# A change to a kernel

A Trainium2 kernel in raw Bass. Each change is traced through the code before it is run; then its result is given, and at the end why.

## The inputs

From the reference program:

~~~python
D_MODEL = 1024
BATCH = 1
SEQ = 128
DEPTH = 2
DEC_BATCH = 1
DEC_SEQ = 512
PAST_LEN = 128
GRID_W = 64
HEAD_DIM = 64
H_A = 4
H_B = 8
H_C = 8
KV_C = 2
NA_KH = 8
NA_KW = 16
ROPE_THETA = 10000.0
N_EXPERTS = 16
N_GROUPS = 4
EXPERTS_PER_GROUP = N_EXPERTS // N_GROUPS
TOP_K = 2
D_EXPERT = 256
Q_BLOCK = 128
N_BRANCH = 3
BRANCH_W = H_B * HEAD_DIM
LN_EPS = 1e-5
RMS_EPS = 1e-6
IN_SPLITS = (2 * H_A * HEAD_DIM, 2 * H_A * HEAD_DIM, H_A * 2 * HEAD_DIM,
             H_B * HEAD_DIM, H_B * HEAD_DIM, H_B * HEAD_DIM,
             H_C * HEAD_DIM, KV_C * HEAD_DIM, KV_C * HEAD_DIM)
V_PIECES = (2, 5, 8)
kernel_name = 'hybrid_diffusion_parallel_mixer_step'
~~~

The reference program's inputs, by name, type and shape:

~~~text
x_prompt: float32 [1, 128, 1024]
x_sample: float32 [1, 512, 1024]
c: float32 [1, 1024]
cache_a_k: float32 [1, 2, 128, 2, 4, 64]
cache_a_v: float32 [1, 2, 128, 4, 128]
cache_b_k: float32 [1, 2, 128, 8, 64]
cache_b_v: float32 [1, 2, 128, 8, 64]
cache_c_k: float32 [1, 2, 128, 2, 64]
cache_c_v: float32 [1, 2, 128, 2, 64]
c_ctx: float32 [1024]
w_mod: float32 [2, 1024, 6144]
b_mod: float32 [2, 6144]
w_in: float32 [2, 1024, 3840]
w_gate: float32 [2, 1024, 3072]
b_gate: float32 [2, 3072]
lam: float32 [2, 4, 64]
a_subln: float32 [2, 128]
rpb: float32 [2, 8, 15, 31]
c_qnorm: float32 [2, 64]
c_knorm: float32 [2, 64]
w_br: float32 [2, 3, 512, 1024]
w_o: float32 [2, 1024, 1024]
ln_g: float32 [2, 2, 1024]
ln_b: float32 [2, 2, 1024]
w_router: float32 [1024, 16]
router_bias: float32 [16]
moe_w1: float32 [2, 16, 1024, 256]
moe_w3: float32 [2, 16, 1024, 256]
moe_w2: float32 [2, 16, 256, 1024]
~~~

## The kernel

This version passes the check below. Parts that the changes do not touch are left out, as marked.

~~~python
import math
import numpy as np
import concourse.bass as bass
from concourse import mybir
from contextlib import ExitStack
D = 1024
KB = D // 128
DEPTH = 2
LAT = 4
NT = LAT + 1
CTX = LAT
TOK = NT * 128
LTOK = LAT * 128
HD = 64
NE = 16
# ... lines 16 to 53 left out
NB = NE + 1
# ... lines 55 to 113 left out
def build_kernel(nc, A, OUT):
    f32, bf16, u32, i32 = mybir.dt.float32, mybir.dt.bfloat16, mybir.dt.uint32, mybir.dt.int32
    ALU, ACT, AX = mybir.AluOpType, mybir.ActivationFunctionType, mybir.AxisListType
    ctx = ExitStack()
    def sb(name, shape):
        return ctx.enter_context(nc.sbuf_tensor(name, shape, f32))
    sems = []
    def sem(name):
        s = ctx.enter_context(nc.semaphore(name))
        sems.append(s)
        return s
    with ctx:
# ... lines 126 to 151 left out
        idx = ctx.enter_context(nc.sbuf_tensor("idx", [128, NE + 1], u32))
        yrow = ctx.enter_context(nc.sbuf_tensor("yrow", [128, 2, NT], u32))
        ovi = ctx.enter_context(nc.sbuf_tensor("ovi", [128, EXTRA + 1], i32))
        small_i = sb("small_i", [128, 2])
# ... lines 156 to 163 left out
        def area(start, size):
            return R[:, start:start + size]
# ... lines 166 to 181 left out
        squares = area(9728, 1024).rearrange("p (s n) -> p s n", s=2)
        gain_cos = area(11264, 512).rearrange("p (w t d) -> p w t d", w=2, t=LAT)
# ... lines 184 to 190 stand in the diff
        yg = area(10240, 512)
        h2 = area(13824, 2048).rearrange("p (s n) -> p s n", s=2)
        SH = area(15872, 2048).rearrange("p (v n) -> p v n", v=2)
        SC = area(24064, 2048).rearrange("p (v n) -> p v n", v=2)
        route = area(11264, 20 * NT * NE).rearrange("p (a t e) -> p a t e", a=20, t=NT)
# ... lines 196 to 198 left out
        G2 = area(15872, 2048).rearrange("p (v n) -> p v n", v=2)
        zf = zT[:].rearrange("p k t -> p (k t)")
        xg = zf[:, 0:3072].rearrange("p (s n) -> p s n", s=3)
        xgT = zf[:, 3072:5120].rearrange("p (s k t) -> p s k t", s=2, k=KB)
        ysb = area(0, 2048).rearrange("p (s n) -> p s n", s=2)
# ... lines 204 to 209 stand in the diff
        rowsF = area(0, 2048).rearrange("p (a n) -> p a n", a=2)
        def flat(bank, n):
            return ps[:, bank:bank + 2, :].rearrange("p b n -> p (b n)")[:, 0:n]
# ... lines 213 to 238 left out
        pe_rt, pe_h, pe_e = sem("router_ready"), sem("hidden_ready"), sem("expert_ready")
        v_chain = sem("dve_chain")
# ... lines 241 to 243 left out
        mrow_out = sem("mod_rows_stored")
        g1_in, g_in, g2_in = sem("first_gate_loaded"), sem("modulation_rows_loaded"), sem("second_gate_loaded")
# ... lines 246 to 253 stand in the diff
        v_rinv, v_prow, v_oev, v_anorm = sem("rinv_ready"), sem("probs_normed"), sem("o_kept"), sem("diff_out_normed")
# ... lines 255 to 260 stand in the diff
        v_gain, g_x = sem("gain_applied"), sem("offset_added")
        v_lam, v_x = sem("lambda_dots"), sem("x_final")
# ... lines 263 to 269 left out
            def step(self, ins, s, wait=True):
                ins.then_inc(s, 1)
                self.n[s.num] = self.n.get(s.num, 0) + 1
                if wait:
                    self.eng.wait_ge(s, self.n[s.num])
# ... lines 275 to 281 left out
        QU = [i for i, (br, c, t) in enumerate(PU) if CHUNK_TYPE[c] != "v"]
        def by_dve(c, t):
            return c in (6, 7) or (c in (0, 1) and t < LAT)
        DU = [i for i, (br, c, t) in enumerate(PU) if by_dve(c, t)]
        AU = [i for i, (br, c, t) in enumerate(PU) if not by_dve(c, t) or c in (6, 7)]
# ... lines 287 to 306 left out
        def chunk_banks(c):
            br, kind, i, n = c
# ... lines 309 to 362 left out
        def mod_columns(ch, src):
            cols = modcol[:].rearrange("p (j b) v -> p j b v", b=4)
            biased = bmod[:, 0:16].rearrange("p (j b) -> p j b", b=4).unsqueeze(3).to_broadcast([128, STRIPS, 4, 2])
            ch.step(nc.vector.tensor_tensor(cols, src.rearrange("p (b j v) -> p j b v", b=4, v=2), biased, ALU.add), v_chain)
            shift, scale = modcol[:, 0:KB, :], modcol[:, KB:2 * KB, :]
            ch.step(nc.vector.tensor_scalar(scale, scale, 1.0, None, ALU.add), v_chain)
            term = small[:, 40:56].rearrange("p (k v) -> p k v", v=2)
            gain, offset = (lncol[:, a, :].unsqueeze(2).to_broadcast([128, KB, 2]) for a in range(2))
            ch.step(nc.vector.tensor_tensor(term, scale, offset, ALU.mult), v_chain)
            ch.step(nc.vector.tensor_tensor(shift, shift, term, ALU.add), v_chain)
            ch.step(nc.vector.tensor_tensor(scale, scale, gain, ALU.mult), v_mod)
        y_all = A["y_rows"].rearrange("b p n -> (b p) n")
        def fetch_outputs(pool, t):
            for k, Y in enumerate((Y1, Y2)):
                pool.indirect_dma_start(out=Y[:, t, :], out_offset=None, in_=y_all,
                                        in_offset=bass.IndirectOffsetOnAxis(ap=yrow[:, k, t:t + 1], axis=0)).then_inc(yt_in[t], 16)
        def fetch_and_scale(pool, ch):
            for t in range(4):
                fetch_outputs(pool, t)
            scale_power(pool, ch, 0)
# ... lines 383 to 400 stand in the diff
            pieces, n_pieces = STREAM[layer], len(STREAM[layer])
            last_layer = layer + 1 == DEPTH
            tail_slots = [slot_of(layer, i) for i in range(n_pieces - 3, n_pieces)]
            with nc.Block() as block:
                @block.sync
                def _(sp):
                    if layer == 0:
                        sp.dma_start(cs[:], A["cs"]).then_inc(cs_in, 16)
                        sp.dma_start(sel[:], A["sel"]).then_inc(sel_in, 16)
# ... lines 410 to 414 left out
                    def load(i, lay, at):
                        s = slot_of(layer, i)
                        sp.dma_start(ring[:, s, :], A["wall"][lay, at]).then_inc(full[s], 16)
                    if layer:
                        for t in range(NT):
                            sp.wait_ge(yt_in[t], 32)
# ... lines 421 to 438 left out
                def _(pool):
                    ch = Chain(pool)
                    if layer == 0:
                        ch.step(nc.gpsimd.memset(half[:], -0.5), g_half)
                        pool.wait_ge(pe_mod, 1)
                        pool.dma_start(zf[:, 0:256 + 2 * NT], A["counting"]).then_inc(count_in, 16)
                        for n, t in names:
                            pool.dma_start(t[:], A[n]).then_inc(consts_in, 16)
# ... lines 447 to 451 left out
                    def load_bias(b):
                        pool.dma_start(WB[:], A["bias"][layer, 2 * b:2 * b + 2].rearrange("s p r u -> p s r u")).then_inc(bias_in, 16)
# ... lines 454 to 463 left out
                    for br in range(3):
# ... lines 465 to 467 left out
                        elif layer:
                            for t in range(NT):
                                pool.wait_ge(a_n, t + 1)
                            pool.dma_start(A["x_state"].rearrange("t p n -> p t n"), x[:]).then_inc(x_out, 16)
                        pool.dma_start(KT[:, 0:ns, 640:768], A["cache_kT"][layer, br][:, 0:ns, :]).then_inc(cache_k_in, 16)
                        pool.dma_start(V[:, 5, 0:vw], A["cache_v"][layer, br][:, 0:vw]).then_inc(cache_v_in, 16)
# ... lines 474 to 482 left out
                        for c in CHUNKS[br]:
# ... lines 484 to 502 left out
                            if typ in ("v", "kv"):
                                pool.wait_ge(a_copy, AU.index(i) + 1)
                                pool.dma_start(OUT[("av", "bv", "cv")[br]][layer], V[:, CTX, 0:vw]).then_inc(new_v_out, 16)
# ... lines 506 to 517 left out
                    pool.dma_start(rows[:], A["rows"][layer]).then_inc(rows_in, 16)
                    pool.wait_ge(mrow_out, 16 * 2 * STRIPS)
                    def spread(dst, q, s):
                        for v in range(2):
                            pool.dma_start(dst[:, v, :], A["mrows"][v, q].partition_broadcast(128)).then_inc(s, 16)
                    spread(G1, 0, g1_in)
                    spread(SH, 1, g_in)
                    spread(SC, 2, g_in)
                    if not last_layer:
                        pool.wait_ge(v_z, 3 * KB)
                        pool.dma_start(par[:], A["par"][layer + 1]).then_inc(next_par_in, 16)
                    for t in range(NT):
                        pool.wait_ge(v_lnv, (NT if layer else 0) + t + 1)
                        ch.step(nc.gpsimd.tensor_tensor(lnst[:, t, 15:16], small[:, 32 + t:33 + t], half[:, 0:1], ALU.pow), g_rs)
                    def gather(e, s):
                        pool.indirect_dma_start(out=xg[:, s, :], out_offset=None, in_=A["h_rows"],
# ... lines 534 to 546 stand in the diff
                    pool.wait_ge(rows_in, 16)
                    if layer == 0:
# ... lines 549 to 556 left out
                    pool.wait_ge(g2_in, 32)
                    for s in range(3):
                        pool.wait_ge(xg_in[s], 16 * len(range(s, NB, 3)))
                    pool.dma_reset(all_sems)
                @block.tensor
                def _(pe):
                    piece, owed, waited = [0], [0], set()
                    by_pe = [i for i in range(n_pieces) if not summed_by_dve(layer, i)]
                    def take(kind, j=0):
                        i = by_pe[piece[0] + j]
                        assert pieces[i][1][0] == kind, (pieces[i], kind)
# ... lines 568 to 849 left out
                    def transpose_h2(t):
                        pe.wait_ge(v_h2, t + 1)
# ... lines 852 to 904 left out
                    last.then_inc(pe_rank, 1)
                    def fill_slots(e):
# ... lines 907 to 911 left out
                        last.then_inc(pe_idx, 1)
                    def transpose_tokens(e):
                        pe.wait_ge(xg_in[e % 3], 16 * (e // 3 + 1))
                        if e:
                            pe.wait_ge(a_xg, e)
# ... lines 917 to 919 left out
                        last.then_inc(pe_xg, 1)
# ... lines 921 to 925 left out
                                          xgT[:, e % 2, k, :], k == 0, k == KB - 1, frees=k < KB - 1)
                        return last
# ... lines 928 to 934 stand in the diff
                                last = mm(ps[:, 4 + n, :], he[:, e % 2, m, :], w[:, m, 512 * n:512 * n + 512], m == 0, m == 1, frees=False)
                        last.then_inc(pe_e, 1)
# ... lines 937 to 939 left out
                    for e in range(NB):
                        pe.wait_ge(a_xg, e + 1)
# ... lines 942 to 944 left out
                        if e + 1 < NB:
# ... lines 946 to 954 left out
                        if e + 3 < NB:
                            fill_slots(e + 3)
                    expert_out(NB - 1, take("w2"))
# ... lines 958 to 960 left out
                def _(act):
# ... lines 962 to 975 left out
                    def store_mod(g):
                        for j in range(STRIPS):
                            q, half_row = divmod(STRIPS * (g - 1) + j, 2)
                            act.dma_start(A["mrows"][:, q, 512 * half_row:512 * half_row + 512], modraw[32 * j:32 * j + 2, :]).then_inc(mrow_out, 16)
                        n_stored[0] += 1
                    def modulate(t):
                        v = int(t == CTX)
                        for k in range(KB // 2 if layer else KB):
# ... lines 984 to 988 left out
                            ch.step(nc.scalar.activation(hT[:, k, 128 * t:128 * t + 128], src, ACT.Identity, scale=modcol[:, KB + k, v:v + 1],
                                                         bias=modcol[:, k, v:v + 1]), a_hT)
                    def norm_tile(t):
                        act.wait_ge(v_nmr, t + 1)
                        ch.step(nc.scalar.activation(x[:, t, :], x[:, t, :], ACT.Identity, scale=lnst[:, t, 15:16], bias=lnst[:, t, 14:15]), a_n)
                    if layer == 0:
                        act.dma_start(ident[:], A["ident"]).then_inc(ident_in, 16)
                        for t in range(NT):
                            act.dma_start(x[:, t, :], A["x"][t]).then_inc(xt_in[t], 16)
                        act.dma_start(par[:], A["par"][0]).then_inc(par_in, 16)
                        act.wait_ge(cs_in, 16)
                        ch.step(nc.scalar.activation(cexp, cs[:], ACT.Exp, scale=-1.0), a_cs)
                        for t in range(NT):
                            act.wait_ge(pe_xT, 2 * t + 2)
                            ch.step(nc.scalar.copy(hT[:, :, 128 * t:128 * t + 128], flat(4 * (t % 2), 1024).rearrange("p (k n) -> p k n", k=KB)), a_raw)
                        keep_mod(6)
                        act.wait_ge(v_mod, 1)
                        modulate(CTX)
# ... lines 1007 to 1014 stand in the diff
                        if q >= 2:
                            act.wait_ge(pe_tp, q - 1)
# ... lines 1017 to 1019 left out
                    def keep_unit(q):
# ... lines 1021 to 1024 left out
                        if CHUNK_TYPE[c] == "q":
                            ch.step(nc.scalar.activation(QT[:, :, 128 * t:128 * t + 128], src, ACT.Copy, scale=HD ** -0.5), a_qk)
                        else:
                            ch.step(nc.scalar.copy(KT[:, 0:nb, 128 * t:128 * t + 128], src), a_qk)
                    def project(br):
                        for c in CHUNKS[br]:
# ... lines 1031 to 1038 stand in the diff
                                    act.wait_ge(pe_acc, i + 1)
                                    if br == 2:
                                        q = QU.index(i)
# ... lines 1042 to 1044 left out
                                        ch.step(nc.scalar.activation(squares[:, q % 2, 0:n], ps[:, bank_of(i), 0:n], ACT.Square), a_raw_c)
                                        ins = nc.scalar.copy(raw[:, q % 2, 0:n], ps[:, bank_of(i), 0:n])
# ... lines 1047 to 1052 left out
                                    elif CHUNK_TYPE[c] in ("v", "kv"):
                                        if t == CTX and br:
# ... lines 1055 to 1060 left out
                                    if c != 6:
                                        ch.step(nc.scalar.copy(dst, src), a_copy)
# ... lines 1063 to 1077 left out
                    def gates(br, hs):
                        for h in hs:
# ... lines 1080 to 1087 left out
                            ch.step(nc.scalar.activation(sg[br][:, m, 320 * part:320 * part + 320], ps[:, 6 + part, 0:320], ACT.Tanh,
                                                         scale=0.5, bias=bgate[:, 8 * br + m:8 * br + m + 1]), a_sg)
# ... lines 1090 to 1132 left out
                    for br in range(3):
                        project(br)
                        attend(br)
                        if layer == 0 and br == 0:
                            for lo in range(NE + 1, NE + EXTRA, 4):
                                n = min(4, NE + EXTRA - lo)
                                act.dma_start(A["y_rows"][lo:lo + n], A["x"][0:n]).then_inc(y_init, 16)
                    def keep_h2(t):
                        act.wait_ge(v_h2, t + 1)
                        act.dma_start(A["h_rows"][128 * t:128 * t + 128, :], h2[:, t % 2, :]).then_inc(h_out[t % 2], 16)
                        act.wait_ge(pe_hT, t + 1)
                        ch.step(nc.scalar.copy(hT[:, :, 128 * t:128 * t + 128], flat(6, 1024).rearrange("p (k t) -> p k t", k=KB)), a_h2T)
                    act.wait_ge(v_z, 3 * KB)
                    for t in range(NT):
                        act.dma_start(x[:, t, :], (A["x_state"] if layer else A["x"])[t]).then_inc(xt_in[t], 16)
# ... lines 1148 to 1150 left out
                    ch.step(nc.scalar.activation(route[:, 0].rearrange("p t e -> p (t e)"), ps[:, 5, 0:NT * NE], ACT.Exp, scale=-1.0), a_rt)
                    if not last_layer:
                        keep_mod(1)
                    def keep_tokens(e):
                        act.wait_ge(pe_xg, e + 1)
# ... lines 1156 to 1178 stand in the diff
                def _(dve):
                    ch = Chain(dve)
                    V_ = nc.vector
                    def lambdas():
# ... lines 1183 to 1185 left out
                        ch.step(V_.reduce_sum(small[:, 0:2], lp, axis=AX.X), v_lam)
# ... lines 1187 to 1191 left out
                    def negated_mean(t):
                        dve.wait_ge(g_rs, t + 1)
                        ch.step(V_.tensor_scalar(lnst[:, t, 14:15], lnst[:, t, 12:13], lnst[:, t, 15:16], -1.0, ALU.mult, ALU.mult), v_nmr)
                    def modulate_half(t):
                        v = int(t == CTX)
# ... lines 1197 to 1219 left out
                        dve.wait_ge(consts_in, 16 * len(names))
                    else:
# ... lines 1222 to 1228 stand in the diff
                                add_outputs(ch, t)
                            if t:
                                modulate_half(t - 1)
                    def rope(dst, src, cos, sin, nh, s):
                        c = cos.unsqueeze(1).to_broadcast([128, nh, HD])
# ... lines 1234 to 1237 left out
                        for a in range(2):
                            sa = sn[:, :, a].unsqueeze(1).to_broadcast([128, nh, HD // 2])
                            ch.step(V_.tensor_tensor(tb[:, :, :, a], sp2[:, :, :, 1 - a], sa, ALU.mult), v_chain)
                        ch.step(V_.tensor_tensor(dst, dst, tb.rearrange("p h i b -> p h (i b)"), ALU.add), s)
                    def gain_tables():
                        for n, w in enumerate((qnw, knw)):
                            ch.step(V_.tensor_tensor(gain_cos[:, n], cosT[:], w.unsqueeze(1).to_broadcast([128, LAT, HD]), ALU.mult), v_chain)
                            w2 = w.rearrange("p (i b) -> p i b", b=2)
                            s2, g2 = (a.rearrange("p t (i b) -> p t i b", b=2) for a in (sinT[:], gain_sin[:, n]))
                            for a in range(2):
                                ch.step(V_.tensor_tensor(g2[:, :, :, a], s2[:, :, :, a],
                                                         w2[:, :, 1 - a].unsqueeze(1).to_broadcast([128, LAT, HD // 2]), ALU.mult), v_chain)
                    def mean_squares(n, w):
                        ch.step(V_.tensor_tensor(tmpB[:, 0:n * w], tmpA[:, 0:n * w], tmpA[:, 0:n * w], ALU.mult), v_chain)
                        ch.step(V_.reduce_sum(small[:, 0:n], tmpB[:, 0:n * w].rearrange("p (h d) -> p h d", h=n), axis=AX.X), v_chain)
# ... lines 1253 to 1477 left out
                    def op2(dst, a, b, op):
                        ch.step(V_.tensor_tensor(dst, a, b, op), v_chain)
                    def wide(a, n):
                        return a.to_broadcast([128, NT, n])
                    score, selv, m_, val, one, two = (plane(k) for k in range(6))
# ... lines 1483 to 1487 left out
                    T = [tiny(k) for k in range(8)]
# ... lines 1489 to 1495 left out
                    def first_best(dst, v, idx, n, tmp, top):
# ... lines 1497 to 1500 left out
                        op2(dst, tmp, wide(top, n), ALU.is_equal)
                    top = T[7][:, :, 0:1]
                    first_best(T[0], T[4], eidx[:, NE - 4:NE], 4, T[1], top)
                    ch.step(V_.tensor_scalar(T[1], T[0], -FAR, FAR, ALU.mult, ALU.add), v_chain)
                    m4 = m_.rearrange("p t (g e) -> p t g e", g=4)
                    op2(m4, grp, T[1].unsqueeze(3).to_broadcast([128, NT, 4, 4]), ALU.add)
                    first_best(one, m_, eidx[:], NE, val, top)
                    ch.step(V_.scalar_tensor_tensor(m_, one, 3 * FAR, m_, ALU.mult, ALU.add), v_chain)
                    first_best(two, m_, eidx[:], NE, val, top)
                    both, w_, rank1, rk1, er = (plane(k) for k in (6, 7, 8, 9, 11))
                    ch.step(V_.tensor_tensor(selbf[:], one, two, ALU.add), v_rt)
                    op2(both, one, two, ALU.add)
                    dve.wait_ge(pe_rank, 1)
                    rank = ps[:, 4, 0:NT * NE].rearrange("p (t e) -> p t e", t=NT)
                    ch.step(V_.scalar_tensor_tensor(rk1, rank, 1.0, both, ALU.add, ALU.mult), v_chain)
                    def slot_onehot(e):
                        if e >= 2:
                            dve.wait_ge(pe_idx, e - 1)
                        if e == NE:
                            further_ranks(ch, 0)
                            ch.step(V_.tensor_tensor(hot[:, e % 2], route[:, 13, :, 0:1].to_broadcast([128, NT, 128]),
                                                     iota1[:].unsqueeze(1).to_broadcast([128, NT, 128]), ALU.is_equal), v_hot)
                            return
                        ch.step(V_.tensor_tensor(hot[:, e % 2], rk1[:, :, e:e + 1].to_broadcast([128, NT, 128]),
                                                 iota1[:].unsqueeze(1).to_broadcast([128, NT, 128]), ALU.is_equal), v_hot)
                    def slot_tokens(e):
# ... lines 1527 to 1532 stand in the diff
                    slot_tokens(1)
                    slot_onehot(2)
                    slot_tokens(2)
                    slot_onehot(3)
# ... lines 1537 to 1543 stand in the diff
                    ch.step(V_.tensor_scalar(rank1, rank, 1.0, None, ALU.add), v_rank)
                    nb = BLOCKS - 1
                    ch.step(V_.tensor_scalar(thr[:, 0:nb], iota1[:, 0:nb], 128.0, 1.0, ALU.mult, ALU.add), v_chain)
                    op2(flag.rearrange("p (e b) -> p e b", b=nb), n_e.unsqueeze(2).to_broadcast([128, NE, nb]),
                        thr[:, 0:nb].unsqueeze(1).to_broadcast([128, NE, nb]), ALU.is_gt)
# ... lines 1549 to 1556 left out
                    op2(t0, a.unsqueeze(1).to_broadcast([128, EXTRA, 64]), iota1[:, 0:EXTRA].unsqueeze(2).to_broadcast([128, EXTRA, 64]), ALU.is_equal)
                    op2(t0, t0, flag.unsqueeze(1).to_broadcast([128, EXTRA, 64]), ALU.mult)
                    c3 = code.rearrange("p (e b) -> p e b", b=nb)
                    for k in range(2):
                        if k == 0:
                            ch.step(V_.tensor_scalar(c3, ebase[:, 1, :].unsqueeze(2).to_broadcast([128, NE, nb]), 3.0, None, ALU.mult), v_chain)
                        else:
                            op2(c3, thr[:, 0:nb].unsqueeze(1).to_broadcast([128, NE, nb]), thr[:, 0:nb].unsqueeze(1).to_broadcast([128, NE, nb]), ALU.max)
                            ch.step(V_.tensor_scalar(c3, c3, -1.0, None, ALU.add), v_chain)
                        op2(t1, t0, code.unsqueeze(1).to_broadcast([128, EXTRA, 64]), ALU.mult)
                        ch.step(V_.reduce_sum(ovf[:, k, 0:EXTRA].unsqueeze(2), t1, axis=AX.X), v_chain)
# ... lines 1568 to 1572 left out
                    ch.step(V_.tensor_scalar(delta, delta, float(NE - 1), 128.0, ALU.add, ALU.mult), v_chain)
                    op2(er, rank1, ebase[:, 0, :].unsqueeze(1).to_broadcast([128, NT, NE]), ALU.add)
                    ch.step(V_.tensor_scalar(rank1, rank1, 128.0, None, ALU.is_gt), v_chain)
                    op2(rank1, rank1, delta.unsqueeze(1).to_broadcast([128, NT, NE]), ALU.mult)
                    op2(er, er, rank1, ALU.add)
# ... lines 1578 to 1597 stand in the diff
                            slot_tokens(e + 3)
                        if e == 2:
                            for k in (5, 6):
                                ch.step(V_.tensor_scalar(rows[:, k, :], rows[:, k, :], ALPHA, None, ALU.mult), v_G)
                        if 3 <= e < 3 + NT:
# ... lines 1603 to 1611 stand in the diff
                with nc.Fori(1, n_extra) as j:
                    with nc.Block() as block:
                        @block.sync
                        def _(sp):
                            first = sp.value_load(ovi[0:1, bass.ds(j, 1)], min_val=0, max_val=3 * (NE - 1))
                            for n, s in enumerate(tail_slots):
                                sp.dma_start(ring[:, s, :], A["wall"][layer, first + (MOE0 + n)]).then_inc(full[s], 16)
                            for s in tail_slots:
                                sp.wait_ge(full[s], 16)
                        @block.gpsimd
                        def _(pool):
# ... lines 1623 to 1629 stand in the diff
                            pe.wait_ge(v_hot, 1)
                            for t in range(NT):
                                last = nc.tensor.matmul(ps[:, 6, 0:2], hot[:, 0, t, :], tokid[:, t, :], start=t == 0, stop=t == NT - 1)
                            last.then_inc(pe_idx, 1)
# ... lines 1634 to 1637 left out
                            last.then_inc(pe_xg, 1)
                            pe.wait_ge(a_xg, 1)
                            for n, s in enumerate(tail_slots[0:2]):
# ... lines 1641 to 1653 left out
                            last.then_inc(pe_e, 1)
                        @block.scalar
                        def _(act):
                            act.wait_ge(pe_xg, 1)
# ... lines 1658 to 1666 stand in the diff
                        def _(dve):
                            ch = Chain(dve)
                            further_ranks(ch, bass.ds(j, 1))
                            ch.step(nc.vector.tensor_tensor(hot[:, 0], route[:, 13, :, 0:1].to_broadcast([128, NT, 128]),
                                                            iota1[:].unsqueeze(1).to_broadcast([128, NT, 128]), ALU.is_equal), v_hot)
# ... lines 1672 to 1681 stand in the diff
            def _(sp):
                sp.dma_start(rowsF[:], A["last_rows"]).then_inc(rows_in, 16)
# ... lines 1684 to 1693 left out
            def _(act):
                ch = Chain(act)
                def squares(t):
# ... lines 1697 to 1713 stand in the diff
                    ch.step(nc.vector.tensor_scalar(small[:, 32 + t:33 + t], lnst[:, t, 13:14], 1.0 / D, LN_EPS, ALU.mult, ALU.add), v_lnv)
                def scaled(t):
                    ch.step(nc.vector.scalar_tensor_tensor(x[:, t, :], x[:, t, :], lnst[:, t, 14:15], rowsF[:, 0, :], ALU.add, ALU.mult), v_chain)
                    dve.wait_ge(g_rs, t + 1)
                    ch.step(nc.vector.scalar_tensor_tensor(x[:, t, :], x[:, t, :], lnst[:, t, 15:16], rowsF[:, 1, :], ALU.mult, ALU.add), v_x)
# ... lines 1719 to 1753 left out
def lay_out(i):
    f = np.float32
    L = DEPTH
# ... lines 1757 to 1823 left out
    rows = np.empty((L, 8, D), f)
# ... lines 1825 to 1828 left out
        rows[l, 3], rows[l, 4] = gain, offset
        rows[l, 5], rows[l, 6] = i["ln_g"][l, 0], i["ln_b"][l, 0]
        rows[l, 7] = i["b_mod"][l, 5 * D:6 * D]
# ... lines 1832 to 1859 left out
def kernel(**inputs):
# ... lines 1861 to 1864 left out
    nc = bacc.Bacc("TRN2", target_bir_lowering=False, num_devices=1)
    A = {k[3:]: nc.dram_tensor(k, v.shape, f32, kind="ExternalInput").ap() for k, v in arrays.items()}
# ... lines 1867 to 1872 stand in the diff
    OUT = {k: nc.dram_tensor("out_" + k, s, f32, kind="ExternalOutput").ap() for k, s in shapes.items()}
    build_kernel(nc, A, OUT)
    r = run_bass_kernel_spmd(nc, [arrays], core_ids=[0]).results[0]
    y = r["out_y"].reshape(TOK, D)
    ys = np.empty((LTOK, D), np.float32)
    ys[positions()] = y[:LTOK]
    return (y[LTOK:][None], ys[None],
# ... lines 1880 to 1882 left out
~~~

## The check

Each version is built for the chip and then run in the instruction-level simulator with its race detector on. The run must end, and the outputs must be finite and agree with the reference within bounds. A version can fail by a data race, a semaphore race, a deadlock, NaN or inf, wrong values, a read of memory that it has not written, or a refusal by the build. The simulator fills memory that was never written with NaN and refuses most reads of bytes that still belong to an earlier tile.

## Change 1, to the kernel above

~~~diff
--- before.py
+++ after.py
@@ -184,7 +184,6 @@
         gain_sin = area(11776, 512).rearrange("p (w t d) -> p w t d", w=2, t=LAT)
         cexp = area(18176, KB * 32).rearrange("p (k n) -> p k n", k=KB)
         lnst = area(26112, 16 * NT).rearrange("p (t a) -> p t a", t=NT)
-        wts = area(26112 + 16 * NT, 2 * NT).rearrange("p (k t) -> p k t", k=2)
         x = area(18944, 5120).rearrange("p (t n) -> p t n", t=NT)
         rows = area(0, 8192).rearrange("p (a n) -> p a n", a=8)
         G1 = area(8192, 2048).rearrange("p (v n) -> p v n", v=2)
@@ -204,6 +203,10 @@
         he = area(2048, 512).rearrange("p (s m t) -> p s m t", s=2, m=2)
         sig = area(2560, 256).rearrange("p (m t) -> p m t", m=2)
         hot = area(10240, 640).bitcast(bf16).rearrange("p (s t n) -> p s t n", s=2, t=NT)
+        slot_w = area(2816, NB * NE).rearrange("p (b e) -> p b e", b=NB)
+        extra_w = area(2816 + NB * NE, NE + 1)
+        in_ctx = area(2816 + NB * NE + 32, 2 * NB).rearrange("p (v b) -> p v b", v=2)
+        gsel = [area(4096, 1024), area(17920, 1024)]
         Y1 = zf.rearrange("p (t n) -> p t n", t=NT)
         Y2 = area(8704, 5120).rearrange("p (t n) -> p t n", t=NT)
         ps = ctx.enter_context(nc.psum_tensor("ps", [128, 8, 512], f32))
@@ -246,8 +249,8 @@
         h_out, y_out = [sem("expert_inputs_stored_0"), sem("expert_inputs_stored_1")], [sem("expert_outputs_stored_0"), sem("expert_outputs_stored_1")]
         xg_in = [sem(f"tokens_gathered_{s}") for s in range(3)]
         yt_in = [sem(f"outputs_gathered_{t}") for t in range(NT)]
-        a_xg, a_y, a_ln = sem("expert_input_kept"), sem("expert_output_kept"), sem("x_scaled")
-        a_w, pe_rank, pe_idx, pe_xg = sem("first_output_weighed"), sem("ranks_counted"), sem("slots_filled"), sem("tokens_transposed")
+        a_xg, a_ln = sem("expert_input_kept"), sem("x_scaled")
+        pe_rank, pe_idx, pe_xg = sem("ranks_counted"), sem("slots_filled"), sem("tokens_transposed")
         v_h2, v_rt, v_hot, v_idx, v_nmr = sem("h2_ready"), sem("chosen_ready"), sem("slot_onehot_ready"), sem("slot_tokens_ready"), sem("mean_ready")
         v_yrow, v_ov = sem("output_rows_ready"), sem("extra_blocks_ready")
         v_mod, v_unit, v_bias, v_max = sem("mod_columns_ready"), sem("unit_normed"), sem("scores_moved"), sem("max_ready")
@@ -255,6 +258,8 @@
         v_sq, v_z, v_G, v_ln = sem("squares_summed"), sem("z_ready"), sem("gate_rows_kept"), sem("x_normed")
         v_rank = sem("ranks_kept")
         v_pt = sem("third_chunk_kept")
+        v_w, w_out, wg_in = sem("weights_ready"), sem("weights_stored"), [sem(f"slot_weights_gathered_{n}") for n in range(3)]
+        a_gsel, v_y = sem("latent_gate_taken"), sem("expert_output_kept")
         between_in = sem("values_between_tiles_copied")
         v_lnv, v_he = sem("variance_ready"), sem("expert_hidden_kept")
         v_sum, g_gated = sem("outputs_summed"), sem("outputs_gated")
@@ -383,18 +388,26 @@
             fetch_outputs(pool, 4)
             for t in range(1, NT):
                 scale_power(pool, ch, t)
-        def weigh(act, ch, t):
-            act.wait_ge(yt_in[t], 32)
-            ch.step(nc.scalar.activation(Y1[:, t, :], Y1[:, t, :], ACT.Copy, scale=wts[:, 0, t:t + 1]), a_w)
-        def combine(dve, ch, t):
-            dve.wait_ge(a_w, t + 1)
-            ch.step(nc.vector.scalar_tensor_tensor(Y1[:, t, :], Y2[:, t, :], wts[:, 1, t:t + 1], Y1[:, t, :], ALU.mult, ALU.add), v_chain)
+        def first_outputs(dve, ch, t):
+            dve.wait_ge(yt_in[t], 32)
+            ch.step(nc.vector.tensor_tensor(x[:, t, :], x[:, t, :], Y1[:, t, :], ALU.add), v_chain)
         def add_outputs(ch, t):
-            ch.step(nc.vector.tensor_tensor(Y1[:, t, :], Y1[:, t, :], G2[:, int(t == CTX), :], ALU.mult), v_chain)
-            ch.step(nc.vector.tensor_tensor(x[:, t, :], x[:, t, :], Y1[:, t, :], ALU.add), v_chain)
+            ch.step(nc.vector.tensor_tensor(x[:, t, :], x[:, t, :], Y2[:, t, :], ALU.add), v_chain)
             for n in range(2):
                 half_stats(ch, t, n)
             whole_stats(ch, t)
+        def slot_gate(act, ch, e, n):
+            act.wait_ge(v_G, n)
+            ch.step(nc.scalar.activation(gsel[e % 2], G2[:, 0, :], ACT.Copy, scale=in_ctx[:, 1, e:e + 1]), a_gsel)
+        def gate_output(ch, e, w, s):
+            ch.step(nc.vector.scalar_tensor_tensor(gsel[e % 2], G2[:, 1, :], in_ctx[:, 0, e:e + 1], gsel[e % 2], ALU.mult, ALU.add), v_chain)
+            ch.step(nc.vector.scalar_tensor_tensor(ysb[:, e % 2, :], flat(4, 1024), w, gsel[e % 2], ALU.mult, ALU.mult), s)
+        def extra_weight(ch):
+            ch.step(nc.vector.tensor_tensor(extra_w[:, 0:NE], slot_w[:, NE, :], route[:, 12, 0, :], ALU.mult), v_chain)
+            ch.step(nc.vector.reduce_sum(extra_w[:, NE:NE + 1], extra_w[:, 0:NE], axis=AX.X), v_chain)
+        def context_flags(ch, e):
+            for v, op in enumerate((ALU.is_ge, ALU.is_lt)):
+                ch.step(nc.vector.tensor_scalar(in_ctx[:, v, e:e + 1], small_i[:, 0:1], float(LTOK), None, op), v_chain)
         names = [("cosT", cosT), ("sinT", sinT),
                  ("mask", mask), ("wr", wr), ("rbias", rbias), ("eidx", eidx), ("iota1", iota1), ("ebase", ebase)]
         for layer in range(DEPTH):
@@ -534,13 +547,24 @@
                                                 in_offset=bass.IndirectOffsetOnAxis(ap=idx[:, e:e + 1], axis=0)).then_inc(xg_in[s], 16)
                     pool.wait_ge(h_out[0], 16 * ((NT + 1) // 2))
                     pool.wait_ge(h_out[1], 16 * (NT // 2))
+                    def gather_weights(e):
+                        if e >= 3:
+                            pool.wait_ge(v_y, e - 2)
+                        pool.indirect_dma_start(out=slot_w[:, e, :], out_offset=None, in_=A["comb"],
+                                                in_offset=bass.IndirectOffsetOnAxis(ap=idx[:, e:e + 1], axis=0)).then_inc(wg_in[e % 3], 16)
                     for e in range(NB):
                         pool.wait_ge(v_idx, e + 1)
                         if e >= 3:
                             pool.wait_ge(pe_xg, e - 2)
                         gather(e, e % 3)
-                    pool.wait_ge(v_h2, NT)
-                    spread(G2, 3, g2_in)
+                        if e == 2:
+                            pool.wait_ge(v_h2, NT)
+                            spread(G2, 3, g2_in)
+                            pool.wait_ge(w_out, 16)
+                        for n in range(3) if e == 2 else range(e, e + (e > 2)):
+                            gather_weights(n)
+                    for n in range(3):
+                        pool.wait_ge(wg_in[n], 16 * len(range(n, NB, 3)))
                     for s in (cache_k_in, cache_v_in):
                         pool.wait_ge(s, 48)
                     pool.wait_ge(bias_in, 16 * 4)
@@ -928,7 +952,7 @@
                     def expert_out(e, w):
                         pe.wait_ge(v_he, e + 1)
                         if e:
-                            pe.wait_ge(a_y, e)
+                            pe.wait_ge(v_y, e)
                         w = w.rearrange("p (m n) -> p m n", m=2)
                         for n in range(2):
                             for m in range(2):
@@ -1007,8 +1031,6 @@
                         gate_lambda()
                     else:
                         gate_lambda()
-                        weigh(act, ch, 0)
-                        weigh(act, ch, 1)
                         norm_tile(0)
                         modulate(0)
                     def tok_free(q):
@@ -1031,8 +1053,6 @@
                             for t in range(NT):
                                 i = PU.index((br, c, t))
                                 if layer and i + 1 < NT:
-                                    if t + 2 < NT:
-                                        weigh(act, ch, t + 2)
                                     norm_tile(t + 1)
                                     modulate(t + 1)
                                 if i in AU:
@@ -1156,23 +1176,24 @@
                         if e >= 2:
                             act.wait_ge(pe_h, e - 1)
                         ch.step(nc.scalar.copy(xgT[:, e % 2].rearrange("p k t -> p (k t)"), flat(2, 1024)), a_xg)
-                    def keep_output(e):
-                        act.wait_ge(pe_e, e + 1)
-                        if e >= 2:
-                            act.wait_ge(y_out[e % 2], 16 * (e // 2))
-                        ch.step(nc.scalar.copy(ysb[:, e % 2, :], flat(4, 1024)), a_y)
+                    def store_output(e):
+                        act.wait_ge(v_y, e + 1)
                         act.dma_start(A["y_rows"][e], ysb[:, e % 2, :]).then_inc(y_out[e % 2], 16)
                     keep_tokens(0)
+                    act.wait_ge(v_w, 1)
+                    act.dma_start(A["comb"].rearrange("(t p) e -> p t e", p=128), route[:, 7]).then_inc(w_out, 16)
+                    gates_ready = 2 + 10 + 2 + (2 if layer else 0)
                     for e in range(NB):
                         if e + 1 < NB:
                             keep_tokens(e + 1)
-                        if e:
-                            keep_output(e - 1)
                         act.wait_ge(pe_h, e + 1)
                         if e:
                             act.wait_ge(v_he, e)
                         ch.step(nc.scalar.activation(sig.rearrange("p m t -> p (m t)"), ps[:, e % 2, 0:256], ACT.Tanh, scale=0.5), a_esg)
-                    keep_output(NB - 1)
+                        if e:
+                            store_output(e - 1)
+                        slot_gate(act, ch, e, gates_ready)
+                    store_output(NB - 1)
                     for s in range(2):
                         act.wait_ge(y_out[s], 16 * len(range(s, NB, 2)))
                 @block.vector
@@ -1222,7 +1243,7 @@
                         lambdas()
                         for t in range(NT + 1):
                             if t < NT:
-                                combine(dve, ch, t)
+                                first_outputs(dve, ch, t)
                             if t:
                                 negated_mean(t - 1)
                             if t < NT:
@@ -1527,6 +1548,7 @@
                         dve.wait_ge(pe_idx, e + 1)
                         ch.step(V_.reduce_sum(small_i[:, 0:1], ps[:, 6, 0:2], axis=AX.X), v_chain)
                         ch.step(V_.tensor_copy(idx[:, e:e + 1], small_i[:, 0:1]), v_idx)
+                        context_flags(ch, e)
                     slot_onehot(0)
                     slot_tokens(0)
                     slot_onehot(1)
@@ -1537,7 +1559,7 @@
                     op2(w_, both, score, ALU.mult)
                     ch.step(V_.reduce_sum(top, w_, axis=AX.X), v_chain)
                     ch.step(V_.reciprocal(top, top), v_chain)
-                    op2(w_, w_, wide(top, NE), ALU.mult)
+                    ch.step(V_.tensor_tensor(w_, w_, wide(top, NE), ALU.mult), v_w)
                     n_e, thr = ovq[:, 0, 0:NE], ovq[:, 1, :]
                     flag, pos, pos2, code = (ovq[:, k, :] for k in range(2, 6))
                     ch.step(V_.tensor_scalar(n_e, ps[:, 4, 256:256 + NE], 1.0, None, ALU.add), v_chain)
@@ -1578,20 +1600,33 @@
                     for k, hot1 in enumerate((one, two)):
                         op2(val, er, hot1, ALU.mult)
                         ch.step(V_.reduce_sum(T[0][:, :, 0:1], val, axis=AX.X), v_chain)
-                        ch.step(V_.tensor_copy(yrow[:, k, :], T[0][:, :, 0]), v_chain)
-                        op2(val, w_, hot1, ALU.mult)
-                        ch.step(V_.reduce_sum(wts[:, k, :].unsqueeze(2), val, axis=AX.X), v_yrow)
+                        ch.step(V_.tensor_copy(yrow[:, k, :], T[0][:, :, 0]), v_yrow)
                     if not last_layer:
                         dve.wait_ge(next_par_in, 16)
                         dve.wait_ge(pe_ext, 1 + (layer == 0))
                         mod_columns(ch, ps[:, 4, 384:416])
+                    def keep_output(e):
+                        dve.wait_ge(wg_in[e % 3], 16 * (e // 3 + 1))
+                        if e == NE:
+                            extra_weight(ch)
+                        dve.wait_ge(a_gsel, e + 1)
+                        dve.wait_ge(pe_e, e + 1)
+                        if e >= 2:
+                            dve.wait_ge(y_out[e % 2], 16 * (e // 2))
+                        gate_output(ch, e, slot_w[:, e, e:e + 1] if e < NE else extra_w[:, NE:NE + 1], v_y)
                     for e in range(NB):
+                        if e:
+                            keep_output(e - 1)
                         dve.wait_ge(a_esg, e + 1)
                         bank = ps[:, e % 2, :].rearrange("p (j m t) -> p j m t", j=2, m=2)
                         ch.step(V_.scalar_tensor_tensor(sig, sig, 1.0, bank[:, 0], ALU.add, ALU.mult), v_chain)
                         if e >= 2:
                             dve.wait_ge(pe_e, e - 1)
                         ch.step(V_.scalar_tensor_tensor(he[:, e % 2], sig, 0.5, bank[:, 1], ALU.mult, ALU.mult), v_he)
+                        if e == 0:
+                            dve.wait_ge(g2_in, 32)
+                            for v in range(2):
+                                ch.step(V_.tensor_tensor(G2[:, v, :], G2[:, v, :], rows[:, 7, :], ALU.add), v_G)
                         if e + 3 < NB:
                             if e + 4 < NB:
                                 slot_onehot(e + 4)
@@ -1603,9 +1638,7 @@
                             t = e - 3
                             ch.step(V_.scalar_tensor_tensor(x[:, t, :], x[:, t, :], lnst[:, t, 12:13], rows[:, 5, :], ALU.subtract, ALU.mult), v_chain)
                             ch.step(V_.scalar_tensor_tensor(x[:, t, :], x[:, t, :], lnst[:, t, 15:16], rows[:, 6, :], ALU.mult, ALU.add), v_x)
-                    dve.wait_ge(g2_in, 32)
-                    for v in range(2):
-                        ch.step(V_.tensor_tensor(G2[:, v, :], G2[:, v, :], rows[:, 7, :], ALU.add), v_G)
+                    keep_output(NB - 1)
             n_extra = nc.values_load(ovi[0:1, EXTRA:EXTRA + 1], min_val=0, max_val=EXTRA)
             nc.all_engine_barrier(sems_to_clear=all_sems)
             with nc.If(n_extra > 1):
@@ -1623,7 +1656,10 @@
                             pool.wait_ge(v_idx, 1)
                             pool.indirect_dma_start(out=xg[:, 0, :], out_offset=None, in_=A["h_rows"],
                                                     in_offset=bass.IndirectOffsetOnAxis(ap=idx[:, NE:NE + 1], axis=0)).then_inc(xg_in[0], 16)
+                            pool.indirect_dma_start(out=slot_w[:, NE, :], out_offset=None, in_=A["comb"],
+                                                    in_offset=bass.IndirectOffsetOnAxis(ap=idx[:, NE:NE + 1], axis=0)).then_inc(wg_in[0], 16)
                             pool.wait_ge(xg_in[0], 16)
+                            pool.wait_ge(wg_in[0], 16)
                             pool.dma_reset(all_sems)
                         @block.tensor
                         def _(pe):
@@ -1658,9 +1694,9 @@
                             nc.scalar.copy(xgT[:, 0].rearrange("p k t -> p (k t)"), flat(2, 1024)).then_inc(a_xg, 1)
                             act.wait_ge(pe_h, 1)
                             nc.scalar.activation(sig.rearrange("p m t -> p (m t)"), ps[:, 0, 0:256], ACT.Tanh, scale=0.5).then_inc(a_esg, 1)
-                            act.wait_ge(pe_e, 1)
-                            nc.scalar.copy(ysb[:, 0, :], flat(4, 1024)).then_inc(a_y, 1)
-                            act.wait_ge(a_y, 1)
+                            act.wait_ge(v_G, 1)
+                            nc.scalar.activation(gsel[NE % 2], G2[:, 0, :], ACT.Copy, scale=in_ctx[:, 1, NE:NE + 1]).then_inc(a_gsel, 1)
+                            act.wait_ge(v_y, 1)
                             act.dma_start(A["y_rows"][NE + j], ysb[:, 0, :]).then_inc(y_out[0], 16)
                             act.wait_ge(y_out[0], 16)
                         @block.vector
@@ -1672,10 +1708,17 @@
                             dve.wait_ge(pe_idx, 1)
                             ch.step(nc.vector.reduce_sum(small_i[:, 0:1], ps[:, 6, 0:2], axis=AX.X), v_chain)
                             ch.step(nc.vector.tensor_copy(idx[:, NE:NE + 1], small_i[:, 0:1]), v_idx)
+                            for v, op in enumerate((ALU.is_ge, ALU.is_lt)):
+                                ch.step(nc.vector.tensor_scalar(in_ctx[:, v, NE:NE + 1], small_i[:, 0:1], float(LTOK), None, op), (v_chain, v_G)[v])
                             dve.wait_ge(a_esg, 1)
                             bank = ps[:, 0, :].rearrange("p (j m t) -> p j m t", j=2, m=2)
                             ch.step(nc.vector.scalar_tensor_tensor(sig, sig, 1.0, bank[:, 0], ALU.add, ALU.mult), v_chain)
                             ch.step(nc.vector.scalar_tensor_tensor(he[:, 0], sig, 0.5, bank[:, 1], ALU.mult, ALU.mult), v_he)
+                            dve.wait_ge(wg_in[0], 16)
+                            extra_weight(ch)
+                            dve.wait_ge(a_gsel, 1)
+                            dve.wait_ge(pe_e, 1)
+                            gate_output(ch, NE, extra_w[:, NE:NE + 1], v_y)
                     nc.all_engine_barrier(sems_to_clear=all_sems)
         with nc.Block() as block:
             @block.sync
@@ -1697,17 +1740,13 @@
                     act.wait_ge(v_nmr, t + 1)
                     ch.step(nc.scalar.activation(Y2[:, t, :], x[:, t, :], ACT.Square, bias=lnst[:, t, 14:15], accum_out=lnst[:, t, 13:14]), a_n)
                 for t in range(NT):
-                    weigh(act, ch, t)
-                    if t:
-                        squares(t - 1)
-                squares(NT - 1)
+                    squares(t)
             @block.vector
             def _(dve):
                 ch = Chain(dve)
                 def summed(t):
-                    combine(dve, ch, t)
-                    ch.step(nc.vector.tensor_tensor(Y1[:, t, :], Y1[:, t, :], G2[:, int(t == CTX), :], ALU.mult), v_chain)
-                    ch.step(nc.vector.scalar_tensor_tensor(x[:, t, :], x[:, t, :], 1.0, Y1[:, t, :], ALU.mult, ALU.add, accum_out=lnst[:, t, 12:13]), v_chain)
+                    first_outputs(dve, ch, t)
+                    ch.step(nc.vector.scalar_tensor_tensor(x[:, t, :], x[:, t, :], 1.0, Y2[:, t, :], ALU.mult, ALU.add, accum_out=lnst[:, t, 12:13]), v_chain)
                     ch.step(nc.vector.tensor_scalar(lnst[:, t, 14:15], lnst[:, t, 12:13], -1.0 / D, None, ALU.mult), v_nmr)
                 def variance(t):
                     dve.wait_ge(a_n, t + 1)
@@ -1867,6 +1906,7 @@
     A["x_state"] = nc.dram_tensor("x_state", (NT, 128, D), f32, kind="Internal").ap()
     A["h_rows"] = nc.dram_tensor("h_rows", (TOK, D), f32, kind="Internal").ap()
     A["y_rows"] = nc.dram_tensor("y_rows", (NE + EXTRA, 128, D), f32, kind="Internal").ap()
+    A["comb"] = nc.dram_tensor("comb", (TOK, NE), f32, kind="Internal").ap()
     A["mrows"] = nc.dram_tensor("mrows", (2, 4, D), f32, kind="Internal").ap()
     shapes = {"y": (NT, 128, D), "ak": (DEPTH, 128, 512), "av": (DEPTH, 128, 512), "bk": (DEPTH, 128, 512),
               "bv": (DEPTH, 128, 512), "ck": (DEPTH, 128, 128), "cv": (DEPTH, 128, 128)}
~~~

### Trace

**Step 1. The hunks in order.**
- Areas: `wts` goes. `slot_w` takes 2816..3088, `extra_w` 3088..3105, `in_ctx` 3120..3154. `gsel` takes 4096..5120 and 17920..18944.
- Semaphores: `a_y` and `a_w` go. `v_w`, `w_out`, three `wg_in`, `a_gsel` and `v_y` come.
- Helpers: `weigh` and `combine` go. `first_outputs`, `slot_gate`, `gate_output`, `extra_weight` and `context_flags` come.
- Pool: `gather_weights`; the `G2` spread moves to `e == 2`.
- PE: `expert_out` waits on `v_y` instead of `a_y`.
- ACT: the weighing goes; `comb` is stored; `keep_output` becomes `store_output` plus `slot_gate`.
- DVE: flags, the `v_w` step, output gating, and an earlier `G2` bias.
- Extra-block loop, final block and DRAM `comb` follow the same scheme.

**Step 2. Do the new areas hit live bytes?** `rows` is 0..8192 in rows of 1024. `slot_w` covers the tail of row 2 and the first 16 columns of row 3; `in_ctx` lies in row 3; `gsel[0]` is row 4. Rows 3 and 4 hold the gain and offset, whose reader is in left-out lines. `context_flags` is issued on DVE inside `slot_tokens(0)`, after the routing. The pool's weight gathers come after `pool.wait_ge(v_h2, NT)`. `gsel[0]` is first written after `act.wait_ge(v_G, n)`. The rows used later are 5, 6 and 7, that is 5120..8192, which stay clear. `sig` ends at 2816 and `he` at 2560, also clear.

`gsel[1]` ends at 18944, where `x` begins, and starts at 17920, where `SH`/`G2` ends. `cexp` at 18176 is written under `layer == 0` early on. Areas defined in left-out lines cannot be checked there.

**Step 3. Is `comb` whole before it is gathered?** DVE: `ch.step(V_.tensor_tensor(w_, w_, wide(top, NE), ALU.mult), v_w)`. ACT: `act.wait_ge(v_w, 1)`, then the store of `route[:, 7]` with `w_out`. Plane 7 is `w_`, and the view `p t e` has shape 128, 5, 16 on both sides. Pool: `pool.wait_ge(w_out, 16)` before the first weight gather. The DMA page of the Trainium skill makes the full count of 16 the proof that data landed; that is the wait used. No printed line writes `w_` afterwards. Between layers, the pool waits for every `wg_in` before its block ends, so the second layer's store cannot overtake a gather.

**Step 4. Are the `wg_in` counts unambiguous?** At `e == 2` gathers 0, 1, 2 use three different semaphores; at `e` 0 and 1 the range is empty. Gather 3 reuses `wg_in[0]` after `v_y >= 1`, and `v_y` 1 comes from `keep_output(0)`, which had waited `wg_in[0] >= 16`. Gather 16 reuses `wg_in[1]` after `v_y >= 14`, so `keep_output(13)` is over. At most one gather per semaphore is in flight. Final counts: 6, 6 and 5 gathers, matching `len(range(n, NB, 3))`.

**Step 5. Does ACT read `in_ctx[:, 1, e]` after it is written?** `context_flags` steps `v_chain` after `v_idx`, so the gather chain does not order it. For `e` 0 to 2 the flags precede the `G2` additions in DVE order, and `v_G` covers them. For `e = 5`, the flags come in DVE trip 2 through `slot_tokens(e + 3)`. ACT trip 5 waits `v_he >= 5`, raised in DVE trip 4. For 16, trip 13 against `v_he >= 16` from trip 15. The suspicion ends on `act.wait_ge(v_he, e)`.

**Step 6. Is `gsel` reused too soon?** ACT writes slot `e % 2` in trip `e`; the last reader was `gate_output(e - 2)`. `store_output(e - 1)` has just waited `v_y >= e`, later than `v_y` `e - 1`. DVE reads after `a_gsel >= e + 1`. `ysb` on DVE waits `y_out[e % 2] >= 16 * (e // 2)`: for `e = 4`, 32, that is stores 0 and 2. ACT stores after `v_y >= e + 1`.

**Step 7. PSUM banks 4 and 5.** DVE now reads `flat(4, 1024)` after `pe_e >= e + 1`; PE writes output `e` after `v_y >= e`. ACT no longer reads these banks for the expert outputs. `mod_columns` reads bank 4 earlier in DVE order, and `expert_out(0)` waits `v_he >= 1`. No overlap is left.

**Step 8. Can the loop lock?** Start: ACT `keep_tokens(0)`, then `v_w`, which DVE raises after `slot_tokens(2)` and `slot_onehot(3)`, needing only `pe_idx` 3. DVE trip 0: `a_esg >= 1`, `v_he` 1, then `g2_in >= 32`, supplied by the pool after gather 2 and before its `w_out` wait. ACT then runs `slot_gate(0)`.

Trip 1: DVE `keep_output(0)` needs `wg_in[0]`, `a_gsel` 1 and `pe_e` 1. PE output 0 needs `v_he` 1. ACT does the sigmoid for expert 1 before `store_output(0)`, so `a_esg` 2 does not hang on `v_y` 1.

Trip 8: pool gather of weights 8 waits `v_y >= 6`, from DVE trip 6; tokens 9 wait `v_idx >= 10`, also from DVE trip 6. PE's expert 9 is wanted only later. End: `keep_output(16)` waits `a_gsel` 17, issued by ACT after `store_output(15)`, whose `v_y` 16 comes in DVE trip 16 before its `a_esg` wait. ACT issues the last sigmoid before that store. No cycle, although part of PE's loop is left out.

**Step 9. Does `gates_ready` equal the real count?** It is 14 in layer 0, 16 in layer 1. The two `G2` additions now come at `e == 0`, before the two `ALPHA` steps at `e == 2`, so the latter must not count. The earlier `v_G` steps are left out. Two for `G1`, and ten for five operations on two row variants (the shape of `mod_columns`), would give 12 before `G2`; this is arithmetic consistency, not proof. Too large a number would hang; too small could race.

**Step 10. Is the algebra kept?** Before: `x + G2 * (w1*Y1 + w2*Y2)`. Now each slot is multiplied by its token's `comb` weight for expert `e` and by `G2[:, 0]` or `G2[:, 1]`, chosen by `small_i >= 512`. Empty slots give token 0, with finite values, and no `yrow` names them. For block 16, `extra_weight` picks a column with `route[:, 12, 0, :]`; `further_ranks` is left out, so whether that plane is a clean one-hot is not shown. `slot_onehot(16)` runs at DVE trip 12, before `keep_output(16)`.

**Step 11. Operands.** `scale=` takes a `[128, 1]` fp32 pointer. `gate_output` has one PSUM tensor and SBUF operands, all starting at partition 0, which keeps the VectorE page's hang rule away. All are fp32; the `comb` gather has `[128, 16]` rows.

**Step 12. Extra loop and the tail.** DVE's second flag step raises `v_G` to 1, which ACT awaits. `wg_in[0]` is awaited by pool and DVE. `gsel[0]` and `ysb[:, 0]` match `NE % 2 == 0`; barriers clear semaphores. `v_yrow` still gets two steps. In the next layer and the final block `first_outputs` waits `yt_in[t] >= 32`, covering both `Y1` and `Y2`. The final `squares` overwrites `Y2` after `v_nmr`, later than its read.

**Step 13. Weighing.** No printed line gives a fault. The riskiest new access is ACT's read of `in_ctx`, published after `v_idx`; `act.wait_ge(v_he, e)` closes it. The remaining doubt is the hidden `v_G` count and plane 12. A pass is forecast.

Verdict before the run: it passes the check (chance of passing: 77 in 100).

### Result

The version passed the check. It also gave the right result on a Trainium2 chip.

## Why change 1 passed

A near version failed with a semaphore race:

~~~text
SemaphoreRace: DVE (I-7604) waits for semaphore $209 slot_weights_gathered_0 >= 16, which can be met by Pool (I-560) (incremented it to 16) and also by Pool (I-574) (incremented it to 32): on hardware the wait may pass after either.
~~~

From that version to this one:

~~~diff
--- before.py
+++ after.py
@@ -549,4 +549,6 @@
                     pool.wait_ge(h_out[1], 16 * (NT // 2))
                     def gather_weights(e):
+                        if e >= 3:
+                            pool.wait_ge(v_y, e - 2)
                         pool.indirect_dma_start(out=slot_w[:, e, :], out_offset=None, in_=A["comb"],
                                                 in_offset=bass.IndirectOffsetOnAxis(ap=idx[:, e:e + 1], axis=0)).then_inc(wg_in[e % 3], 16)
~~~

The place most easily broken is the sharing of three `wg_in` semaphores among 17 weight gathers. `gather_weights(e)` increments `wg_in[e % 3]`, and DVE's `keep_output(e)` waits for `16 * (e // 3 + 1)` before it multiplies by `slot_w`. Gathers 0 and 3 share `wg_in[0]`.

In the near version nothing made gather 3 follow DVE's wait for 16 or the completion of gather 0. `pe_xg` and `v_idx` advance without `keep_output(0)` having passed that wait. The message names this: DVE's wait for `slot_weights_gathered_0 >= 16` can be met by Pool I-560 (to 16) or I-574 (to 32). These are likely gathers 0 and 3.

The lines that differ, `if e >= 3:` and `pool.wait_ge(v_y, e - 2)`, close it. Gather 3 needs `v_y >= 1`, which `keep_output(0)` raises only after its wait for 16; gather 16 needs `v_y >= 14`, from `keep_output(13)` on the same `wg_in[1]`. So one gather per semaphore is in flight.

The rule is in the message. The Trainium skill's DMA page gives the chip's side: two DMAs in flight on one semaphore can fill a count before the first has landed. The near version on a chip: not run.

The trace in hindsight. The forecast was right. Step 4 decided it: its pairs (gather 3 with `v_y >= 1`, gather 16 with `v_y >= 14`) and its totals 6, 6 and 5 recount correctly, and the near version fails exactly where that wait is missing. Step 13 ranks the `in_ctx` read as riskiest, while the near failure lay at step 4's semaphores; both were closed by the lines quoted. Step 9 rested on left-out `v_G` steps and a guess of ten; the pass shows that waits for 14 and 16 neither hang nor race in the simulator. Step 10 left the plane at `route[:, 12, 0, :]` open, steps 2 and 8 left-out areas and PE lines; the pass raised no fault there. Whether the run entered the extra-block loop is not shown.

To carry over. When gathers rotate over a few semaphores, check that each reuse waits for a signal raised after the consumer passed its wait on the previous count, or for the completion of the gathers which that wait counted, not merely after some other engine has advanced.
